# A change to a kernel

A Trainium2 kernel in Tile. Each change is traced through the code before it is run; then its result is given, and at the end why.

## The inputs

From the reference program:

~~~python
D_MODEL = 1024
BATCH = 1
SEQ = 2048
DEPTH = 1
D_MIX = D_MODEL
CONV_CH = D_MIX // 2
CONV_GROUPS = 8
CONV_WIDTH = 31
SB_HEADS = 8
SB_HEAD_DIM = 64
SB_WIDTH = SB_HEADS * SB_HEAD_DIM
Q_BLOCK = 128
D_FF = int(math.ceil((8 * D_MODEL / 3) / 256) * 256)
IN_COLS = 2 * CONV_CH + 3 * SB_WIDTH
EPS = 1e-6
kernel_name = "hymba_conformer_stickbreaking_sandwich"
_drawn_inputs = setup_inputs
def setup_inputs(seed: int = 0) -> dict:
    key = jax.random.key(seed)
    ks = jax.random.split(key, 16)
    nrm = jax.random.normal
    def gain(k, shape):
        return 1.0 + 0.05 * nrm(k, shape, jnp.float32)
    return {
        "x": nrm(ks[0], (BATCH, SEQ, D_MODEL), jnp.float32),
        "g_pre_mix": gain(ks[1], (DEPTH, D_MODEL)),
        "w_in": nrm(ks[2], (DEPTH, D_MODEL, IN_COLS), jnp.float32) * D_MODEL ** -0.5,
        "conv_w": nrm(ks[3], (DEPTH, CONV_WIDTH, 1, CONV_CH), jnp.float32) * CONV_WIDTH ** -0.5,
        "conv_b": 0.02 * nrm(ks[4], (DEPTH, CONV_CH), jnp.float32),
        "conv_ln_g": gain(ks[5], (DEPTH, CONV_CH)),
        "conv_ln_b": 0.02 * nrm(ks[6], (DEPTH, CONV_CH), jnp.float32),
        "attn_norm_g": gain(ks[7], (DEPTH, SB_HEADS, SB_HEAD_DIM)),
        "w_out": nrm(ks[8], (DEPTH, D_MIX, D_MODEL), jnp.float32) * D_MIX ** -0.5,
        "g_post_mix": gain(ks[9], (DEPTH, D_MODEL)),
        "g_pre_ffn": gain(ks[10], (DEPTH, D_MODEL)),
        "w_gate": nrm(ks[11], (DEPTH, D_MODEL, D_FF), jnp.float32) * D_MODEL ** -0.5,
        "w_up": nrm(ks[12], (DEPTH, D_MODEL, D_FF), jnp.float32) * D_MODEL ** -0.5,
        "w_down": nrm(ks[13], (DEPTH, D_FF, D_MODEL), jnp.float32) * D_FF ** -0.5,
        "g_post_ffn": gain(ks[14], (DEPTH, D_MODEL)),
    }
def setup_inputs(seed=0):
    import zlib
    import numpy as np
    out = dict(_drawn_inputs(seed))
    spreads = {}
    factors = {'conv_b': 3.474, 'conv_ln_b': 6.38}
    for name, (base, spread) in spreads.items():
        noise = np.random.default_rng([zlib.crc32(name.encode()), seed]).standard_normal(out[name].shape)
        drawn = base * np.exp(spread * noise) if base else spread * noise
        out[name] = __import__('jax').numpy.asarray(drawn.astype(out[name].dtype))
    for name, factor in factors.items():
        out[name] = (out[name] * factor).astype(out[name].dtype)
    return out
~~~

## The kernel

This version passes the check below. Parts that the changes do not touch are left out, as marked.

~~~python
from contextlib import ExitStack
from itertools import cycle
import concourse.bass as bass
import concourse.tile as tile
from concourse import mybir
from concourse.masks import make_identity
from concourse._compat import with_exitstack
F32 = mybir.dt.float32
F32R = mybir.dt.float32r
BF16 = mybir.dt.bfloat16
AF = mybir.ActivationFunctionType
ALU = mybir.AluOpType
AX = mybir.AxisListType
PSUM = bass.MemoryType.PSUM
DRAM = bass.MemoryType.DRAM
P = 128
S = 2048
D = 1024
KT = D // P
CH = 512
CB = CH // P
NH = 8
DH = 64
FF = 2816
NF = FF // P
G = 512
NG = S // G
TT = G // P
CW = 31
PAD = CW - 1
EPS = 1e-6
NEG = -1e30
NOM = 4
NA = 6
PLAN = (
    ("prep", 0, 6, ("scaled", 0, 0, 0)),
    ("gv", 0, 44),
    ("qkv", 0, 66, ("stats", 1, 1, 1), ("turned", 1, 8, 1)),
    ("prep", 1, 6),
    ("qkv", 1, 66),
    ("gv", 1, 44, ("stats", 2, 0, 1)),
    ("mix", 0, 0),
    ("out", 0, 48, ("turned", 2, 3, 1)),
    ("prep", 2, 6),
    ("qkv", 2, 66, ("residual", 0, 1, 3)),
    ("gv", 2, 44, ("stats", 3, 0, 1)),
    ("mix", 1, 0),
    ("out", 1, 48, ("turned", 3, 3, 1)),
    ("prep", 3, 6),
    ("qkv", 3, 66, ("residual", 1, 1, 3)),
    ("gv", 3, 44, ("hscaled", 0, 4, 0)),
    ("fprep", 0, 6),
    ("c11", 0, 120, ("hscaled", 1, 1, 0), ("tprep", 0, 4, 4)),
    ("mix", 2, 0),
    ("out", 2, 48),
    ("residual", 2, 0),
    ("hscaled", 2, 0),
    ("fprep", 2, 6),
    ("c11", 2, 120),
)
ATTN = ((100, 0.0), (842, 1.0))
TAPS = ((18, 0.0), (185, 0.168), (228, 0.25), (240, 0.25), (380, 0.418), (392, 0.5), (400, 0.5), (535, 0.668),
        (555, 0.75), (690, 0.75), (838, 1.0))
SUMS = ((250, 0.0), (830, 1.0))
def at(line, pos):
    for (x0, y0), (x1, y1) in zip(line, line[1:]):
        if pos < x1:
            return y0 + (y1 - y0) * max(pos - x0, 0) / (x1 - x0)
    return line[-1][1]
LAG = 4
TAPLAG = 8
FOLD = 3
BACK = 5
class Side:
    def __init__(self, gen, scale=1.0, makes=()):
        self.gen = gen
        self.makes = set(makes)
        self.scale = scale
        self.pos = 0.0
        self.wait = None
        self.over = False
    def step(self):
        if self.over or (self.wait is not None and not self.wait()):
            return False
        self.wait = None
        try:
            r = next(self.gen)
        except StopIteration:
            self.over = True
            return False
        if callable(r):
            self.wait = r
        else:
            self.pos += r * self.scale
        return True
    def reach(self, pos):
        while self.pos < pos and self.step():
            pass
def beside(main, total, sides):
    starts = [sd.pos for sd, _ in sides]
    now = 0.0
    for r in main:
        if callable(r):
            while not r():
                if not any([sd.step() for sd, _ in sides if r.lacks() & sd.makes]):
                    raise RuntimeError("nothing can go on")
            continue
        now += r / total
        for (sd, end), p0 in zip(sides, starts):
            sd.reach(p0 + (end - p0) * min(now, 1.0))
        yield r
@with_exitstack
def layer_kernel(ctx: ExitStack, tc: tile.TileContext, x, xT, g_pre_mix, w_in, conv_w, conv_b, ln_g, ln_b,
                 attn_g, w_out, g_post_mix, g_pre_ffn, w_gate, w_up, w_down, g_post_ffn, out):
    nc = tc.nc
    cp = ctx.enter_context(tc.tile_pool(name="consts", bufs=1))
    dp = ctx.enter_context(tc.tile_pool(name="scratch", bufs=1, space=DRAM))
    wp = ctx.enter_context(tc.tile_pool(name="weights", bufs=2))
    rp = ctx.enter_context(tc.tile_pool(name="rows", bufs=3))
    sp = ctx.enter_context(tc.tile_pool(name="small", bufs=2))
    mm = ctx.enter_context(tc.tile_pool(name="mm", bufs=2, space=PSUM))
    idr = cp.tile([P, P], F32R, name="idr")
    id32 = idr.bitcast(F32)
    nhalf = cp.tile([P, 8], F32, name="nhalf")
    nc.gpsimd.memset(nhalf, -0.5)
    rstd1 = cp.tile([P, S // P], F32, name="rstd1")
    rstd2 = cp.tile([P, S // P], F32, name="rstd2")
    hd = [dp.tile([P, D], F32, name=f"hd{t}") for t in range(S // P)]
    waiting = []
    def const(pool, name, src, shape):
        t = pool.tile(shape, F32, name=name)
        waiting.append((t, src))
        return t
    def load_consts(n):
        for t, src in waiting[:n]:
            nc.sync.dma_start(t, src)
        del waiting[:n]
    gpm = const(cp, "gpm", g_pre_mix, [P, KT])
    def bank(name):
        return mm.tile([P, G], F32, tag="mm", name=name)
    def ev(name, dt=F32, n=G):
        return rp.tile([P, n], dt, tag="ev", name=name, bufs=4)
    def row(name):
        return rp.tile([P, D], F32, tag="row", name=name, bufs=4)
    def gain(src):
        t = rp.tile([P, D], F32, tag="gain", name="gain", bufs=1)
        nc.sync.dma_start(t, src.partition_broadcast(P))
        return t
    def rstd_of(dst, ss, n, tag="ms"):
        w = dst.shape[-1]
        m = sp.tile([P, 8], F32, tag=tag, name=tag, bufs=4)
        nc.gpsimd.tensor_scalar(m[:, 0:w], ss, 1.0 / n, EPS, ALU.mult, ALU.add)
        nc.gpsimd.tensor_tensor(dst, m[:, 0:w], nhalf[:, 0:w], ALU.pow)
    def rms_of(dst, src):
        ss = sp.tile([P, 1], F32, tag="ss", name="ss", bufs=4)
        nc.scalar.activation(ev("junk", BF16, D), src, AF.Square, accum_out=ss)
        rstd_of(dst, ss, D)
    kept = {}
    def load_w(w, dst=None):
        src, n = w
        H = wp.tile([P, D], F32R, tag="wH", name="wH", bufs=3) if dst is None else dst[0]
        L = wp.tile([P, D], F32R, tag="wL", name="wL", bufs=3) if dst is None else dst[1]
        key = id(src), n
        if key in kept:
            for t, k in zip((H, L), kept[key]):
                nc.sync.dma_start(t.bitcast(F32), k)
            return H, L
        raw = wp.tile([P, D], F32, tag="raw", name="raw")
        nc.sync.dma_start(raw, src[n])
        nc.scalar.activation(H, raw, AF.Copy)
        nc.gpsimd.tensor_tensor(L, raw, H.bitcast(F32), ALU.subtract)
        kept[key] = [dp.tile([P, D], F32, name=f"w{i}_{len(kept)}") for i in "HL"]
        for t, k in zip((H, L), kept[key]):
            nc.sync.dma_start(k, t.bitcast(F32))
        return H, L
    class Weights:
        def __init__(self, srcs, ahead=2):
            self.srcs = list(srcs)
            self.tiles = []
            self.n = 0
            self.ahead = ahead
        def next(self):
            while len(self.tiles) < min(self.n + 1 + self.ahead, len(self.srcs)):
                self.tiles.append(load_w(self.srcs[len(self.tiles)]))
            self.n += 1
            return self.tiles[self.n - 1]
    def split(ps, H, L):
        nc.scalar.activation(H, ps, AF.Copy)
        nc.vector.tensor_tensor(L, ps, H.bitcast(F32), ALU.subtract)
    def dense(pss, WH, WL, aH, aL):
        for k in range(KT):
            kc = slice(k * P, (k + 1) * P)
            for t, ps in enumerate(pss):
                nc.tensor.matmul(ps, WL[:, kc], aH[t](k), start=k == 0, stop=False)
            for t, ps in enumerate(pss):
                nc.tensor.matmul(ps, WH[:, kc], aH[t](k), start=False, stop=False)
            for t, ps in enumerate(pss):
                nc.tensor.matmul(ps, WH[:, kc], aL[t](k), start=False, stop=k == KT - 1)
    def to_col(rows, k, Hs, Ls, g, banks=bank):
        ps = banks("tps")
        for t in range(TT):
            nc.tensor.transpose(ps[:, t * P:(t + 1) * P], rows[t][:, k * P:(k + 1) * P], id32)
        H = Hs[k // 4][:, k % 4, :]
        nc.scalar.activation(H, ps, AF.Copy, scale=g[:, k:k + 1])
        nc.vector.scalar_tensor_tensor(Ls[k // 4][:, k % 4, :], ps, g[:, k:k + 1], H.bitcast(F32), ALU.mult,
                                       ALU.subtract)
    A = ExitStack()
    M = ExitStack()
    cm = M.enter_context(tc.tile_pool(name="mixed", bufs=1, side="right"))
    cc = ctx.enter_context(tc.tile_pool(name="mixconsts", bufs=1))
    xp = ctx.enter_context(tc.tile_pool(name="acts", bufs=1))
    C = ExitStack()
    fup = C.enter_context(tc.tile_pool(name="sums", bufs=1))
    vp = C.enter_context(tc.tile_pool(name="conv", bufs=1))
    ap = A.enter_context(tc.tile_pool(name="attn", bufs=2))
    pp = A.enter_context(tc.tile_pool(name="psum", bufs=2, space=PSUM))
    cw = const(cc, "cw", conv_w, [P, CB, CW])
    cb_ = const(cc, "cbias", conv_b, [P, CB])
    lng = const(cc, "lng", ln_g.partition_broadcast(P), [P, CH])
    lnb = const(cc, "lnb", ln_b.partition_broadcast(P), [P, CH])
    ag = const(cc, "ag", attn_g, [P, CB])
    gpf = const(cc, "gpf", g_pre_ffn, [P, KT])
    ident = ev("ident")[:, 0:P]
    make_identity(nc, ident)
    nc.vector.tensor_copy(idr, ident)
    msk = cc.tile([P, P], F32, name="msk")
# ... lines 227 to 229 left out
    one = cc.tile([P, 1], F32, name="one")
    nc.gpsimd.memset(one, 1.0)
    gl = []
    for c in range(CB):
        t = vp.tile([P, PAD + G], F32, name=f"glu{c}")
        nc.gpsimd.memset(t[:, 0:PAD], 0.0)
        gl.append(t)
    qd = {}
    kd = {}
    vd = {}
    for g in range(NG):
        for h in range(NH):
            qd[h, g] = dp.tile([2, DH, G], F32R, name=f"qd{h}_{g}")
            kd[h, g] = dp.tile([P, G], F32R, name=f"kd{h}_{g}")
        for p in range(CB):
            vd[p, g] = dp.tile([P, 2, G], F32R, name=f"vd{p}_{g}")
    done = set()
    class need:
        def __init__(self, *what):
            self.what = what
        def __call__(self):
            return all(w in done for w in self.what)
        def lacks(self):
            return {w[0] for w in self.what if w not in done}
    xs = {}
    rows = {}
    def scaled(T):
        r = row("xrow")
        nc.sync.dma_start(r, x[T * P:(T + 1) * P, :])
        rs = sp.tile([P, 1], F32, tag="rs", name="rs", bufs=4)
        rms_of(rs, r)
        nc.vector.tensor_scalar(r, r, rs, None, ALU.mult)
        rows[T] = r
    rbs = {}
    def stats(T):
        r = row("xrow")
        nc.sync.dma_start(r, x[T * P:(T + 1) * P, :])
        rms_of(rstd1[:, T:T + 1], r)
        done.add(("stats", T))
    def turned(T):
        g, kp = divmod(T, TT)
        if kp == 0:
            assert need(*[("stats", g * TT + t) for t in range(TT)])()
            ps = bank("tps")
            for t in range(TT):
                q = g * TT + t
                nc.tensor.transpose(ps[:, t * P:(t + 1) * P], rstd1[:, q:q + 1].to_broadcast([P, P]), id32)
            rb = fup.tile([P, G], F32, tag="rb", name="rb")
            nc.scalar.activation(rb, ps, AF.Copy)
            rbs[g] = rb
        r = row("xcol").rearrange("p (i t) -> p i t", i=2)
        nc.sync.dma_start(r, xT[g, kp])
        for i in range(2):
            nc.gpsimd.tensor_tensor(r[:, i, :], r[:, i, :], rbs[g], ALU.mult)
        rows["x", T] = r
    def hscaled(T):
        assert ("h", T) in done
        r = row("hrow")
        nc.sync.dma_start(r, hd[T])
        nc.vector.tensor_scalar(r, r, rstd2[:, T:T + 1], None, ALU.mult)
        rows["h", T] = r
    def cols(rs, tiles, g, banks=bank):
        for k in range(KT):
            to_col(rs, k, *tiles, g, banks)
            yield 1
    def prep(g):
        xs[g] = xtiles()
        if g == 0:
            idle = cycle(("z", "at"))
            yield from cols([rows[t] for t in range(TT)], xs[g], gpm,
                            lambda name: pp.tile([P, G], F32, tag=next(idle), name=name))
            return
        Hs, Ls = xs[g]
        for k in range(KT):
            r = rows["x", g * TT + k // 2][:, k % 2, :]
            H = Hs[k // 4][:, k % 4, :]
            nc.scalar.activation(H, r, AF.Copy, scale=gpm[:, k:k + 1])
            nc.vector.scalar_tensor_tensor(Ls[k // 4][:, k % 4, :], r, gpm[:, k:k + 1], H.bitcast(F32), ALU.mult,
                                           ALU.subtract)
            yield 1
    def xtiles():
        Hs, Ls = [], []
        for hf in range(2):
            H = xp.tile([P, 4, G], F32R, tag="xH", name="xH", bufs=2)
            L = xp.tile([P, 4, G], F32R, tag="xL", name="xL", bufs=2)
            Hs.append(H)
            Ls.append(L)
        return Hs, Ls
    base = {"val": 0, "gate": CB, "q": 2 * CB, "k": 3 * CB, "v": 4 * CB}
    def inproj(g, order):
        Hs, Ls = xs[g]
        aH = [lambda k: Hs[k // 4][:, k % 4, :]]
        aL = [lambda k: Ls[k // 4][:, k % 4, :]]
        wts = Weights([(w_in, base[kind] + c) for kind, c in order])
        sg = None
        later = None
        for kind, c in order:
            ps = bank("inps")
            dense([ps], *wts.next(), aH, aL)
            if later is not None:
                later()
                later = None
            if kind == "gate":
                sg = ev("sg")
                nc.scalar.activation(sg, ps, AF.Sigmoid)
            elif kind == "val":
                if g > 0:
                    yield need(("taps", g - 1, c))
                    nc.gpsimd.tensor_copy(gl[c][:, 0:PAD], gl[c][:, G:G + PAD])
                nc.vector.tensor_tensor(gl[c][:, PAD:PAD + G], ps, sg, ALU.mult)
            elif kind == "v":
                vs = ev("vs")
                nc.scalar.activation(vs, ps, AF.Copy)
                def later(c=c, vs=vs):
                    pt = bank("vps").rearrange("p (t h d) -> p t h d", t=TT, h=2)
                    for t in range(TT):
                        nc.tensor.transpose(pt[:, t, :, :].rearrange("p h d -> p (h d)"), vs[:, t * P:(t + 1) * P],
                                            id32)
                    for h in range(2):
                        vt = ev("vt", F32R)
                        v4 = vt.rearrange("p (t l d) -> p t l d", t=TT, l=2)
                        split(pt[:, :, h, :], v4[:, :, 0, :], v4[:, :, 1, :])
                        nc.sync.dma_start(vd[c, g][:, h, :].bitcast(F32), vt.bitcast(F32))
                    done.add(("v", g, c))
            else:
                H = ev("qkH", F32R)
                L = ev("qkL", F32R)
                split(ps, H, L)
                for h in range(2):
                    hp = slice(h * DH, (h + 1) * DH)
                    if kind == "q":
                        dsts = (qd[2 * c + h, g][0], qd[2 * c + h, g][1])
                    else:
                        dsts = (kd[2 * c + h, g][0:DH, :], kd[2 * c + h, g][DH:P, :])
                    nc.sync.dma_start(dsts[0].bitcast(F32), H[hp, :].bitcast(F32))
                    nc.sync.dma_start(dsts[1].bitcast(F32), L[hp, :].bitcast(F32))
            if kind != "v":
                done.add((kind, g, c))
            yield 1
        if later is not None:
            later()
    conv = {}
    def taps(g):
        if g > 0:
            yield need(("mix", g - 1))
        acc = vp.tile([P, CB, G], F32, tag="acc", name="acc", bufs=1)
        conv[g] = acc
        for c in range(CB):
            yield need(("val", g, c))
            a = pp.tile([P, G], F32, tag="cv", name="cv", bufs=1)
            tc.keep_in_program_order(
                nc.vector.tensor_scalar(a, gl[c][:, 0:G], cw[:, c, 0:1], cb_[:, c:c + 1], ALU.mult, ALU.add))
            yield 1
            for k in range(1, CW):
                to = acc[:, c, :] if k == CW - 1 else a
                tc.keep_in_program_order(
                    nc.vector.scalar_tensor_tensor(to, gl[c][:, k:k + G], cw[:, c, k:k + 1], a, ALU.mult, ALU.add))
                yield 1
            done.add(("taps", g, c))
        for _ in range(TAPLAG):
            yield 3
        yield from convnorm(g)
    def convnorm(g):
        acc = conv[g]
        for t in range(TT):
            ts_ = slice(t * P, (t + 1) * P)
            ps = bank("lps")
            for c in range(CB):
                nc.tensor.transpose(ps[:, c * P:(c + 1) * P], acc[:, c, ts_], id32)
            y = vp.tile([P, CH], F32, tag="cy", name="cy", bufs=1)
            nc.scalar.activation(y, ps, AF.Copy)
            st = sp.tile([P, 6], F32, tag="st", name="st")
            nc.vector.bn_stats(st, y)
            mv = sp.tile([P, 3], F32, tag="mv", name="mv")
            nc.vector.bn_aggr(mv[:, 0:2], st)
            rstd_of(mv[:, 2:3], mv[:, 1:2], 1, "msc")
            nc.vector.scalar_tensor_tensor(y, y, mv[:, 0:1], lng, ALU.subtract, ALU.mult)
            nc.vector.scalar_tensor_tensor(y, y, mv[:, 2:3], lnb, ALU.mult, ALU.add)
            s = vp.tile([P, CH], F32, tag="cs", name="cs", bufs=1)
            nc.scalar.activation(s, y, AF.Sigmoid)
            nc.gpsimd.tensor_tensor(s, y, s, ALU.mult)
            for _ in range(LAG):
                yield 3
            pt = bank("cps").rearrange("p (c t) -> p c t", c=CB)
            for c in range(CB):
                nc.tensor.transpose(pt[:, c, :], s[:, c * P:(c + 1) * P], id32)
            nc.scalar.activation(acc[:, :, ts_], pt, AF.Copy)
        done.add(("conv", g))
    mc = {}
    def mix(g, tiles=None):
        yield need(("conv", g), ("attn", g))
        Hs, Ls = xtiles() if tiles is None else tiles()
        mc[g] = (Hs, Ls)
        for k in range(KT):
            m = conv[g][:, k, :] if k < CB else ma[g, k - CB]
            H = Hs[k // CB][:, k % CB, :]
            nc.scalar.activation(H, m, AF.Copy)
            nc.vector.tensor_tensor(Ls[k // CB][:, k % CB, :], m, H.bitcast(F32), ALU.subtract)
        done.add(("mix", g))
        yield 1
    ma = {}
    def attn(g):
        heads = {}
        def begin(h):
            QH = ap.tile([P, G], F32R, tag="QH", name="QH")
            QL = ap.tile([P, G], F32R, tag="QL", name="QL")
            for i in range(2):
                hp = slice(i * DH, (i + 1) * DH)
                nc.sync.dma_start(QH[hp, :].bitcast(F32), qd[h, g][0].bitcast(F32))
                nc.sync.dma_start(QL[hp, :].bitcast(F32), qd[h, g][1].bitcast(F32))
            return dict(QH=QH, QL=QL, prev=[one] * TT, o=None)
        def fetch(h, c):
            K = ap.tile([P, G], F32R, tag="K", name="K")
            V = ap.tile([P, G], F32R, tag="V", name="V")
            nc.sync.dma_start(K.bitcast(F32), kd[h, c].bitcast(F32))
            nc.sync.dma_start(V.bitcast(F32), vd[h // 2, c][:, h % 2, :].bitcast(F32))
            return dict(h=h, c=c, K=K, V=V, A=[])
        def scores(u, j):
            hd_ = heads[u["h"]]
            diag = u["c"] == g
            w = (j + 1) * P if diag else G
            K = u["K"]
            z = pp.tile([P, G], F32, tag="z", name="z")
            js = slice(j * P, (j + 1) * P)
            nc.tensor.matmul(z[:, 0:w], hd_["QL"][:, js], K[:, 0:w], start=True, stop=False)
            nc.tensor.matmul(z[:, 0:w], hd_["QH"][:, js], K[:, 0:w], start=False, stop=True)
            if diag:
                nc.vector.tensor_tensor(z[:, w - P:w], z[:, w - P:w], msk, ALU.add)
            om = ap.tile([P, G + 1], F32, tag="om", name="om", bufs=NOM)
            nc.gpsimd.tensor_copy(om[:, G:G + 1], hd_["prev"][j])
            nc.scalar.activation(om[:, G - w:G], z[:, 0:w], AF.Sigmoid, scale=-0.125)
            a = ap.tile([P, G], F32, tag="A", name="A", bufs=NA)
            nc.scalar.activation(a[:, 0:w], z[:, 0:w], AF.Sigmoid, scale=0.125)
            r = om[:, G - w:G + 1][:, ::-1]
            nc.vector.tensor_tensor_scan(r, r, z[:, 0:1].to_broadcast([P, w + 1]), one, ALU.mult, ALU.bypass)
            nc.gpsimd.tensor_tensor(a[:, 0:w], a[:, 0:w], om[:, G - w + 1:G + 1], ALU.mult)
            pv = sp.tile([P, 1], F32, tag="pv", name="pv", bufs=8)
            nc.gpsimd.tensor_copy(pv, om[:, G - w:G - w + 1])
            hd_["prev"][j] = pv
            u["A"].append(a)
            return w
        def values(u, b):
            hd_ = heads[u["h"]]
            diag = u["c"] == g
            if hd_["o"] is None:
                hd_["o"] = pp.tile([P, G], F32, tag="o", name="o", bufs=1)
            o = hd_["o"]
            q0 = b * P if diag else 0
            pt = pp.tile([P, G], F32, tag="at", name="at")
            for j in range(q0 // P, TT):
                nc.tensor.transpose(pt[:, j * P:(j + 1) * P], u["A"][j][:, b * P:(b + 1) * P], id32)
            TH = ap.tile([P, G], F32R, tag="TH", name="TH")
            TL = ap.tile([P, G], F32R, tag="TL", name="TL")
            split(pt[:, q0:G], TH[:, q0:G], TL[:, q0:G])
            vb = u["V"][:, b * P:(b + 1) * P]
            nc.tensor.matmul(o[:, q0:G], vb, TH[:, q0:G], start=diag and b == 0, stop=False)
            nc.tensor.matmul(o[:, q0:G], vb, TL[:, q0:G], start=False, stop=u["c"] == 0 and b == TT - 1)
            return G - q0
        pair = {}
        def fold_halves(h):
            p = h // 2
            if h % 2 == 0:
                ot = ap.tile([P, TT, 2, DH], F32, tag="ot", name="ot", bufs=1)
                pair[p] = ot
            ot = pair[p]
            oT = heads[h]["oT"]
            pf = pp.tile([P, TT, 2, DH], F32, tag="at", name="pf")
            for j in range(TT):
                nc.tensor.transpose(pf[:, j, :, :].rearrange("p l d -> p (l d)"), oT[:, j * P:(j + 1) * P], id32)
            nc.vector.tensor_reduce(ot[:, :, h % 2, :], pf.rearrange("p t l d -> p t d l"), AX.X, ALU.add)
            if h % 2 == 1:
                o3 = ot.rearrange("p t h d -> p (t h) d")
                sq = ap.tile([P, 2 * TT, DH], F32, tag="oT", name="sq", bufs=1)
                nc.scalar.activation(sq, o3, AF.Square)
                ss = sp.tile([P, 2, 8], F32, tag="ss8", name="ss8")
                nc.vector.tensor_reduce(ss[:, 0, :], sq, AX.X, ALU.add)
                rstd_of(ss[:, 1, :], ss[:, 0, :], DH, "msa")
                nc.vector.tensor_tensor(o3, o3, ss[:, 1, :].unsqueeze(2).to_broadcast([P, 2 * TT, DH]), ALU.mult)
        def back(h):
            p = h // 2
            ot = pair[p]
            pt = pp.tile([P, G], F32, tag="at", name="po")
            for j in range(TT):
                nc.tensor.transpose(pt[:, j * P:(j + 1) * P], ot[:, j, :, :].rearrange("p h d -> p (h d)"), id32)
            m = cm.tile([P, G], F32, tag=f"ma{p}", name="ma", bufs=2)
            nc.scalar.activation(m, pt, AF.Copy, scale=ag[:, p:p + 1])
            ma[g, p] = m
        units = [(h, c) for h in range(NH) for c in range(g, -1, -1)]
        last = None
        later = []
        for n in range(len(units) + 1):
            u = None
            if n < len(units):
                h, c = units[n]
                if c == g:
                    yield need(("q", g, h // 2), ("k", g, h // 2), ("v", g, h // 2))
                    heads[h] = begin(h)
                u = fetch(h, c)
            for i in range(TT):
                w = 0
                if u is not None:
                    w += scores(u, i)
                if last is not None:
                    w += values(last, i)
                later = [(k - 1, fn, a) for k, fn, a in later]
                while later and later[0][0] <= 0:
                    _, fn, a = later.pop(0)
                    if fn is back and g > 1:
                        yield need(("mix", g - 2))
                    fn(a)
                yield w
            if last is not None and last["c"] == 0:
                h = last["h"]
                oT = ap.tile([P, G], F32, tag="oT", name="oT", bufs=1)
                nc.scalar.activation(oT, heads[h]["o"], AF.Copy)
                heads[h]["oT"] = oT
                later.append((FOLD, fold_halves, h))
                if h % 2:
                    later.append((BACK, back, h))
            last = u
        for _, fn, a in later:
            if fn is back and g > 1:
                yield need(("mix", g - 2))
            fn(a)
        done.add(("attn", g))
    ys = {}
    def outproj(g, rows_, n=2):
        Hs, Ls = mc[g]
        wts = Weights([(w_out, n) for n in range(KT)])
        for e in range(2):
            es = slice(e * G, (e + 1) * G)
            for kp in range(0, CB, n):
                ws = [wts.next() for _ in range(n)]
                for t in range(TT):
                    us = slice(t * P, (t + 1) * P)
                    ps = bank("ops")
                    for i in range(2 * n):
                        k = 2 * kp + i
                        H, L = (h[k // CB][:, k % CB, us] for h in (Hs, Ls))
                        WH, WL = (m[:, i % 2 * G:(i % 2 + 1) * G] for m in ws[i // 2])
# ... lines 570 to 572 left out
                    if kp == 0:
                        nc.scalar.activation(rows_[t][:, es], ps, AF.Copy)
                    else:
                        nc.vector.tensor_tensor(rows_[t][:, es], ps, rows_[t][:, es], ALU.add)
                    if t % 2 or n == 1 and t == TT - 1:
# ... lines 578 to 580 left out
    def big():
        t = [cm.tile([P, 2, D], F32, tag="big", name="big", bufs=2) for _ in range(2)]
        return [t[i // 2][:, i % 2, :] for i in range(TT)]
    gpo = []
    def residual(T, keep=False):
# ... lines 586 to 588 left out
        y = ys[g][t]
        r = [ev("xr2") for _ in range(2)]
        for e in range(2):
            nc.sync.dma_start(r[e], x[T * P:(T + 1) * P, e * G:(e + 1) * G])
        rs = sp.tile([P, 1], F32, tag="rs", name="rs", bufs=4)
# ... lines 594 to 601 left out
        if keep:
            nc.scalar.activation(y, y, AF.Copy, scale=rstd2[:, T:T + 1])
            rows["h", T] = y
    HF = NF // 2
    add, sub, mult = ALU.add, ALU.subtract, ALU.mult
    W = (w_gate, w_up)
    def two(t):
        return t[:, 0:G], t[:, G:2 * G]
    def four(t):
        return [t[:, i, :] for i in range(4)]
    def f32(t):
        return t.bitcast(F32)
    def matmul(ps, a, b, **flags):
        return nc.tensor.matmul(ps, a, b, skip_group_check=True, **flags)
    stored = {}
    def store(t, *key, eng=nc.sync):
        stored[key] = dp.tile([P, t.shape[-1]], F32, name="_".join(str(k) for k in key))
        eng.dma_start(stored[key], t)
    fx = {}
    def ffn_in(g):
        Hs, Ls = fx[g] = xtiles()
        for k in range(KT):
            to_col([rows["h", g * TT + t] for t in range(TT)], k, Hs, Ls, gpf)
            for i, ts in enumerate((Hs, Ls)):
                store(f32(ts[k // 4][:, k % 4, :]), "fx", g, k, i)
            yield 1
    def c11(g):
        Hs, Ls = fx[g]
        wts = Weights([(w, j) for j in range(HF) for w in W], 1)
        for j in range(HF):
            ws = [wts.next(), wts.next()]
            pss = [bank("c11") for _ in W]
            for hf in range(2):
                for i, ps in enumerate(pss):
                    WH, WL = ws[i]
                    for k in range(4):
# ... lines 638 to 640 left out
                        matmul(ps, WH[:, kc], Ls[hf][:, k, :], start=False, stop=k == 3)
                    c = ev("c")
                    nc.scalar.activation(c, ps, AF.Copy)
                    store(c, "c11", g, i, j, hf, eng=nc.scalar)
                    yield 0.5
    def sums():
        def piece(w, j, e):
            t = fup.tile([P, G], F32, tag="sum", name="sum", bufs=3)
            nc.sync.dma_start(t, w[j][:, e * G:(e + 1) * G])
            return t
        late = []
        def combine(c, a, b, op, *key):
            nc.gpsimd.tensor_tensor(c, a, b, op)
            late.append((c, *key))
        def flush(n):
            while len(late) > n:
                store(*late.pop(0))
# ... lines 658 to 686 left out
    def input_sums(g, k, tmp):
        def turn(k, name):
            ps = bank(name)
            for t in range(TT):
                nc.tensor.transpose(ps[:, t * P:(t + 1) * P], rows["h", (g + 1) * TT + t][:, k * P:(k + 1) * P], id32)
            return ps
        def piece(k, i):
            t = ev("piece")
            nc.sync.dma_start(t, stored["fx", g, k, i])
            return t
        def halves(n, t):
            H, L = ev("bH", F32R), ev("bL", F32R)
            nc.scalar.activation(H, t, AF.Copy)
            nc.vector.tensor_tensor(L, t, f32(H), sub)
            store(f32(H), "B", g, n, k, 0)
            store(f32(L), "B", g, n, k, 1)
        lo, hi = gpf[:, k:k + 1], gpf[:, k + 4:k + 5]
        t1, b22, t3 = tmp
        p12, p22 = turn(k, "b12"), turn(k + 4, "b22")
        nc.scalar.activation(b22, p22, AF.Copy, scale=hi)
        nc.vector.scalar_tensor_tensor(t1, p12, lo, piece(k, 0), mult, sub)
        nc.vector.scalar_tensor_tensor(t3, p12, lo, b22, mult, sub)
# ... lines 709 to 718 left out
    def tprep(T):
        g, k = divmod(T, TT)
        if k == 0:
            t = cm.tile([P, 2, D], F32, tag="big", name="tmp", bufs=2)
            tmp_[:] = [t[:, i // 2, i % 2 * G:(i % 2 + 1) * G] for i in range(3)]
        input_sums(g, k, tmp_)
    qkv = [(kind, c) for c in range(CB) for kind in ("q", "k", "v")]
    gv = [(kind, c) for c in range(CB) for kind in ("gate", "val")]
    def chain(gens):
        for gen in gens:
            yield from gen
    attn_s = Side(chain(attn(g) for g in range(NG)), 1 / (2 * NH * P * sum(16 * g + 10 for g in range(NG))), ("attn",))
    taps_s = Side(chain(taps(g) for g in range(NG)), 1 / (NG * (CB * CW + 3 * (TAPLAG + LAG * TT))), ("taps", "conv"))
    sums_s = Side(sums(), 1 / (15 * HF))
    fns = {"prep": (prep, 8), "qkv": (lambda g: inproj(g, qkv), 12), "gv": (lambda g: inproj(g, gv), 8),
           "out": (lambda g: outproj(g, big()), 8), "mix": (mix, 1), "fprep": (ffn_in, 8), "c11": (c11, 2 * HF)}
    def each(fn):
        def gen(g):
            for t in range(TT):
                fn(g * TT + t)
                yield 1
        return gen
    fns["residual"], fns["hscaled"] = (each(residual), TT), (each(hscaled), TT)
    quick = {"scaled": scaled, "stats": stats, "turned": turned, "hscaled": hscaled, "residual": residual,
             "tprep": tprep}
    sides = ((attn_s, ATTN), (taps_s, TAPS), (sums_s, SUMS))
    pos = 0
    for name, g, cost, *mid in PLAN:
# ... lines 747 to 752 left out
        def due(n):
            while todo and n >= todo[0][0]:
                _, _, f_, q = todo.pop(0)
                f_(q)
# ... lines 757 to 759 left out
        gen = fn(g)
        for r in beside(gen, total, [(sd, at(line, pos)) for sd, line in sides]):
            n += r
            due(n)
# ... lines 764 to 770 left out
    assert all(sd.over for sd, _ in sides)
    A.close()
    with ExitStack() as E:
        ep = E.enter_context(tc.tile_pool(name="late", bufs=1, reuse_waits="tile"))
        fb = E.enter_context(tc.tile_pool(name="fpsum", bufs=6, space=PSUM, reuse_waits="tile"))
        def gu(name):
            return fb.tile([P, G], F32, tag="gu", name=name)
        def operand(*slots, dt=F32R):
            return [pool.tile([P, 4, G], dt, tag=tag, name=f"{tag}_", bufs=2 if pool is xp else 1)
                    for pool, tag in slots]
        e = [(ep, f"e{i}") for i in range(6)]
        x2 = [(xp, "xH"), (xp, "xL")]
        def late():
            ts = operand(*e[0:4])
            return ts[0:2], ts[2:4]
        for _ in mix(NG - 1, late):
            pass
        for r in gen:
# ... lines 789 to 791 left out
        free = [t[:, 0:G] for t in gl] + [vp.tile([P, CH], F32, tag=n, name=n, bufs=1) for n in ("cy", "cs")]
        free += four(vp.tile([P, CB, G], F32, tag="acc", name="accf", bufs=1))
        free += [fup.tile([P, G], F32, tag="rb", name="rbf")]
        free += [fup.tile([P, G], F32, tag="sum", name="sumf", bufs=3) for _ in range(3)]
# ... lines 796 to 798 left out
        def product(ps, n, A, B, start):
            (AH, AL), (BH, BL) = A[n], B[n]
            for k in range(4):
                kc = slice(k * P, (k + 1) * P)
                for a, b, first, last in ((AL, BH, k == 0, False), (AH, BH, False, False), (AH, BL, False, k == 3)):
                    tc.keep_in_program_order(
                        matmul(ps, a[:, kc], b[:, k, :], start=start and first, stop=last))
        def operands(g, slots):
            B = {}
            for n, sl in slots:
                B[n] = operand(*sl)
                for i, t in enumerate(B[n]):
                    for k in range(4):
                        nc.sync.dma_start(f32(t[:, k, :]), stored["B", g, n, k, i])
            return B
        def weights(i, j, A):
# ... lines 815 to 817 left out
            for ns in ((6, 5), (7, 3)):
                r = wp.tile([P, D], F32, tag="raw", name="raw")
# ... lines 820 to 822 left out
            h = rp.tile([P, D], F32R, tag="row", name="a22h", bufs=4)
            H, L = two(h)
            nc.scalar.activation(H, ra[:, 0:G], AF.Copy)
            nc.vector.tensor_tensor(L, ra[:, 0:G], f32(H), sub)
            A[4] = H, L
            for r, ns in raws:
                yield
                H = wp.tile([P, D], F32R, tag="wH", name="wH", bufs=3)
                L = wp.tile([P, D], F32R, tag="wL", name="wL", bufs=3)
                nc.scalar.activation(H, r, AF.Copy)
                nc.gpsimd.tensor_tensor(L, r, f32(H), sub)
                A[ns[0]], A[ns[1]] = zip(two(H), two(L))
        u = {}
        def gated(at, c):
            s = next(gs)
            nc.scalar.activation(s, c, AF.Sigmoid)
            nc.vector.tensor_tensor(s, c, s, mult)
            u[at] = s
        def times_up(at, c):
            nc.vector.tensor_tensor(u[at], c, u[at], mult)
        def hidden(g, j):
            a11, a12, a21, a22 = u[1, 1], u[2, 1], u[1, 2], u[2, 2]
            s1, s2, s4 = (next(us) for _ in range(3))
            nc.vector.tensor_tensor(s1, a21, a22, add)
            nc.vector.tensor_tensor(s2, s1, a11, sub)
            nc.vector.tensor_tensor(a21, a21, a11, sub)
            nc.vector.tensor_tensor(s4, a12, s2, sub)
            late.extend((t, "u", g, n, j)
                        for n, t in ((1, a11), (4, a22), (7, a21), (2, a12), (5, s1), (6, s2), (3, s4)))
        late = []
        def flush(n):
            for _ in range(min(n, len(late))):
                store(*late.pop(0))
        blocks = [(i, j) for j in range(HF) for i in range(2)]
        def five(g, B, todo):
            NB = len(blocks)
            class Block:
                def __init__(self, n):
                    self.n = n
                    self.i, self.j = blocks[n]
                    self.A = {}
                    self.ahead = weights(*blocks[n], self.A)
                    next(self.ahead)
                    self.s1 = next(s1_)
                    nc.sync.dma_start(self.s1, stored["c11", g, self.i, self.j, 0])
                def mul(self, ps, n, start):
                    product(ps, n, self.A, B, start)
                    flush(2)
                def first(self):
                    self.b2 = gu("b2")
                    self.mul(self.b2, 6, True)
                    self.u2 = next(u_)
                    nc.vector.tensor_tensor(self.u2, self.b2, self.s1, add)
# ... lines 876 to 879 left out
            for n in range(NB):
                out = times_up if b.i else gated
                c = next(c_)
                nc.sync.dma_start(c, stored["c11", g, b.i, b.j, 1])
                b3 = gu("b3")
                b.mul(b3, 5, True)
                nxt = Block(n + 1) if n + 1 < NB else None
                out((1, 1), c)
                b.mul(b.b2, 7, False)
# ... lines 889 to 909 left out
        B = operands(0, [(6, x2), (5, x2), (7, e[4:6]), (3, e[0:2]), (4, e[2:4])])
        todo = {}
        tmp = []
        def tprep2(k):
            if k == 0:
                t = rp.tile([P, D], F32, tag="gain", name="tmp", bufs=1)
                tmp.extend([*two(t), free[15]])
            input_sums(NG - 2, k, tmp)
# ... lines 918 to 920 left out
        R = []
        B2 = {}
        def second():
            M.close()
            R.append(ctx.enter_context(tc.tile_pool(name="ffnt", bufs=1, side="right", reuse_waits="tile")))
            r = [(R[0], f"t{i}") for i in range(4)]
            B2.update(operands(NG - 2, [(6, r[0:2]), (5, r[2:4])]))
# ... lines 928 to 940 left out
        def fetch(g, n, j):
            w, t = next(wr), next(ur)
            plain = {1: (j, 0), 2: (j + HF, 0), 3: (j + HF, 1)}
            if n in plain:
                f, c = plain[n]
                nc.sync.dma_start(w, w_down[f][:, c * G:(c + 1) * G])
            else:
                nc.sync.dma_start(w, stored["wd", n, j])
            nc.sync.dma_start(t, stored["u", g, n, j])
            WH, WL, UH, UL = (next(r) for r in (wHr, wLr, uHr, uLr))
            nc.scalar.activation(WH, w, AF.Copy)
            nc.gpsimd.tensor_tensor(WL, w, f32(WH), sub)
            nc.scalar.activation(UH, t, AF.Copy)
            nc.vector.tensor_tensor(UL, t, f32(UH), sub)
            return WH, WL, UH, UL
        ss = {}
        def squares(T, c, t, eng=nc.gpsimd):
            g, q = T // (2 * TT), T % (2 * TT)
            if g not in ss:
                ss[g] = sp.tile([P, 2, 8], F32, tag="ss8", name="ss")
            nc.scalar.activation(junk, t, AF.Square, scale=D ** -0.5, accum_out=ss[g][:, c, q:q + 1])
            eng.tensor_tensor(t, t, gm[:, c * G:(c + 1) * G], mult)
        def finish(T, r, cs):
            ms = sp.tile([P, 1], F32, tag="msf", name="msf", bufs=4)
            g, q = T // (2 * TT), T % (2 * TT)
            nc.gpsimd.tensor_scalar(ms, ss[g][:, 0, q:q + 1], ss[g][:, 1, q:q + 1], EPS, add, add)
            rs = sp.tile([P, 1], F32, tag="rs", name="rs", bufs=4)
            nc.gpsimd.tensor_tensor(rs, ms, nhalf[:, 0:1], ALU.pow)
            for (c, t) in enumerate(cs):
                cs_ = slice(c * G, (c + 1) * G)
                nc.vector.scalar_tensor_tensor(r[:, cs_], t, rs, r[:, cs_], mult, add)
            nc.sync.dma_start(out[T * P:(T + 1) * P, :], r)
        LASTJ = 3
        slots = [(g, n, j) for g in (0, NG - 2) for n in (1, 2, 6, 7, 4, 5, 3) for j in range(HF)]
        got = []
        jobs = []
        new = cycle((lambda: [gu("dps") for _ in range(TT)],
                     lambda: [gu("dps"), gu("dps"), bank("dps"), bank("dps")]))
        pss = None
        def slot(i, t, ps):
            g, n, j = slots[i]
            WH, WL, UH, UL = got[i]
            tc_ = slice(t * P, (t + 1) * P)
            for a, b, first, last in ((UL, WH, n in (1, 6, 5) and j == 0, False), (UH, WH, False, False),
                                      (UH, WL, False, j == HF - 1)):
                tc.keep_in_program_order(matmul(ps, a[:, tc_], b, start=first, stop=last))
        for i, (g, n, j) in enumerate(slots):
            TA, TB = g * TT, (g + 1) * TT
# ... lines 989 to 996 left out
            if n in (5, 3) and j < TT:
                T, r = (TB + j, hrows[j]) if n == 5 else (TA + j, hrows[TT + j])
                nc.sync.dma_start(r, hd[T])
            if j == HF - 1:
                for t, ps in enumerate(pss):
                    if n == 1:
                        nc.scalar.activation(s1s[t], ps, AF.Copy)
                    elif n == 2:
                        nc.scalar.activation(c11s[t], ps, AF.Copy)
                        jobs.append((squares, TA + t, 0, c11s[t]))
                    elif n in (6, 7):
                        nc.vector.tensor_tensor((u2s if n == 6 else u3s)[t], ps, s1s[t], add)
                    elif n == 4:
                        nc.vector.tensor_tensor(s1s[t], ps, s1s[t], add)
                        jobs.append((squares, TB + t, 0, s1s[t]))
                    elif n == 5:
                        nc.vector.tensor_tensor(u3s[t], ps, u3s[t], add)
                        jobs.append((squares, TB + t, 1, u3s[t]))
                        jobs.append((finish, TB + t, hrows[t], (s1s[t], u3s[t])))
                    else:
                        if ending:
                            for m in range(LASTJ):
                                slot(i - LASTJ + 1 + m, t, ps)
                        nc.vector.tensor_tensor(u2s[t], ps, u2s[t], add)
                        if ending:
                            squares(TA + t, 1, u2s[t], nc.vector)
                            finish(TA + t, hrows[TT + t], (c11s[t], u2s[t]))
                        else:
                            jobs.append((squares, TA + t, 1, u2s[t]))
                            jobs.append((finish, TA + t, hrows[TT + t], (c11s[t], u2s[t])))
# ... lines 1027 to 1031 left out
def _layout(inputs):
    import numpy as np
    a = {k: np.asarray(v) for k, v in inputs.items()}
    def cols(w):
        w = w.reshape(KT, P, -1, P)
        return np.ascontiguousarray(w.transpose(2, 1, 0, 3)).reshape(-1, P, D)
    def halves(w):
        w = w.reshape(CB, 2, P, 2, G)
        return np.ascontiguousarray(w.transpose(3, 0, 2, 1, 4)).reshape(-1, P, D)
    def part(v):
        return np.ascontiguousarray(v.reshape(-1, P).T)
    return [
        ("x", a["x"].reshape(S, D)),
        ("xT", np.ascontiguousarray(a["x"].reshape(NG, G, CB, 2, P).transpose(0, 2, 4, 3, 1))),
        ("g_pre_mix", part(a["g_pre_mix"])),
        ("w_in", cols(a["w_in"])),
        ("conv_w", np.ascontiguousarray(a["conv_w"].reshape(CW, CB, P).transpose(2, 1, 0))),
        ("conv_b", part(a["conv_b"])),
        ("conv_ln_g", a["conv_ln_g"].reshape(CH)),
# ... lines 1051 to 1060 left out
def kernel(**inputs):
    import numpy as _np
    import concourse.bacc as _bacc
    import concourse.tile as _tile
    from concourse import mybir as _mybir
    from concourse.bass_utils import run_bass_kernel_spmd as _run
    nc = _bacc.Bacc("TRN2", target_bir_lowering=False, num_devices=1)
    arrays, args = {}, []
    for name, a in _layout(inputs):
        a = _np.ascontiguousarray(a)
        arrays[f"in_{name}_dram"] = a
        args.append(nc.dram_tensor(f"in_{name}_dram", a.shape, _mybir.dt.from_np(a.dtype), kind="ExternalInput").ap())
    args.append(nc.dram_tensor("out_0_dram", (S, D), _mybir.dt.float32, kind="ExternalOutput").ap())
# ... lines 1074 to 1078 left out
~~~

## The check

Each version is built for the chip and then run in the instruction-level simulator with its race detector on. The run must end, and the outputs must be finite and agree with the reference within bounds. A version can fail by a data race, a semaphore race, a deadlock, NaN or inf, wrong values, a read of memory that it has not written, or a refusal by the build. The simulator fills memory that was never written with NaN and refuses most reads of bytes that still belong to an earlier tile. Tile gives a tile its slot at its first write; tiles of one tag take their slots in the order in which the code first writes them, while other ready work may be reordered; a deadlock over slots is found when the kernel is built.

## Change 1, to the kernel above

~~~diff
--- before.py
+++ after.py
@@ -59,8 +59,7 @@
     ("c11", 2, 120),
 )
 ATTN = ((100, 0.0), (842, 1.0))
-TAPS = ((18, 0.0), (185, 0.168), (228, 0.25), (240, 0.25), (380, 0.418), (392, 0.5), (400, 0.5), (535, 0.668),
-        (555, 0.75), (690, 0.75), (838, 1.0))
+TAPS = ((18, 0.0), (183, 0.168), (347, 0.418), (511, 0.668), (838, 1.0))
 SUMS = ((250, 0.0), (830, 1.0))
 def at(line, pos):
     for (x0, y0), (x1, y1) in zip(line, line[1:]):
@@ -370,10 +369,8 @@
             later()
     conv = {}
     def taps(g):
-        if g > 0:
-            yield need(("mix", g - 1))
         acc = vp.tile([P, CB, G], F32, tag="acc", name="acc", bufs=1)
-        conv[g] = acc
+        conv[g] = dp.tile([P, CB, G], F32, name=f"conv{g}")
         for c in range(CB):
             yield need(("val", g, c))
             a = pp.tile([P, G], F32, tag="cv", name="cv", bufs=1)
@@ -388,9 +385,8 @@
             done.add(("taps", g, c))
         for _ in range(TAPLAG):
             yield 3
-        yield from convnorm(g)
-    def convnorm(g):
-        acc = conv[g]
+        yield from convnorm(g, acc)
+    def convnorm(g, acc):
         for t in range(TT):
             ts_ = slice(t * P, (t + 1) * P)
             ps = bank("lps")
@@ -413,7 +409,9 @@
             pt = bank("cps").rearrange("p (c t) -> p c t", c=CB)
             for c in range(CB):
                 nc.tensor.transpose(pt[:, c, :], s[:, c * P:(c + 1) * P], id32)
-            nc.scalar.activation(acc[:, :, ts_], pt, AF.Copy)
+            r = ev("cr").rearrange("p (c t) -> p c t", c=CB)
+            nc.scalar.activation(r, pt, AF.Copy)
+            nc.scalar.dma_start(conv[g][:, :, ts_], r)
         done.add(("conv", g))
     mc = {}
     def mix(g, tiles=None):
@@ -421,7 +419,11 @@
         Hs, Ls = xtiles() if tiles is None else tiles()
         mc[g] = (Hs, Ls)
         for k in range(KT):
-            m = conv[g][:, k, :] if k < CB else ma[g, k - CB]
+            if k < CB:
+                m = ev("m")
+                nc.sync.dma_start(m, conv[g][:, k, :])
+            else:
+                m = ma[g, k - CB]
             H = Hs[k // CB][:, k % CB, :]
             nc.scalar.activation(H, m, AF.Copy)
             nc.vector.tensor_tensor(Ls[k // CB][:, k % CB, :], m, H.bitcast(F32), ALU.subtract)
~~~

### Trace

1. The hunks, in order.
 - `TAPS`: new breakpoints, so the conv side advances at other points of `PLAN`.
 - `taps`: `need(("mix", g - 1))` goes. `conv[g]` becomes a DRAM tile `[P, CB, G]` named `conv{g}`. `acc` (pool `conv`, tag `acc`, bufs=1) stays as SBUF scratch.
 - `convnorm(g, acc)`: takes `acc` as an argument.
 - End of each `t`: the ACT copy of PSUM `pt` goes to `ev("cr")` (tag `ev`, 4 slots), then `nc.scalar.dma_start` to `conv[g][:, :, ts_]`.
 - `mix`: for `k < CB`, `m = ev("m")` is loaded by `nc.sync.dma_start` from `conv[g][:, k, :]`.

2. Shapes and legality. `ev("cr")` is [128, 512] F32, viewed as [128, 4, 128]; `pt` is [128, 4, 128]; `conv[g][:, :, ts_]` is [128, 4, 128]. `m` and `conv[g][:, k, :]` are both [128, 512]. ACT reads PSUM and writes SBUF, and the DMAs run SBUF to DRAM and back, on ACT and SP queues. The Trainium skill forbids DMA on PSUM (PSUM page). `ev` tiles are 2 KiB in an existing tag, so SBUF does not grow. This closes.

3. Is DRAM `conv[g]` written before it is read? Trips t=0..3 write columns 0..127, 128..255, 256..383 and 384..511 of all four `c`. `done.add(("conv", g))` follows t=3, and `mix` yields `need(("conv", g), ("attn", g))`. The reads therefore come later in code order, and Tile orders the DMAs by tile dependency. Each `g` has its own name, so no reuse happens. Closed.

4. Does dropping the mix wait hurt `acc`? The new `acc` is first written at k=30 of c=0 of group g+1. The last readers of the old one are the `lps` transposes of t=3 in `convnorm(g)`, earlier in code. `mix` no longer reads it. The later `accf` likewise waits only on those transposes. Closed.

5. Is `gl[c]` safe under the new pacing? A `val` of group g still yields `need(("taps", g - 1, c))`, and `taps` needs `("val", g, c)`. Plan positions: gv 1 starts at 188, where the line gives about 0.176, above 124/784=0.158, so taps 0 are done. gv 2 at 352 and gv 3 at 516 are past 0.408 and 0.658. `mix` 0 at 232 sees 0.243 and forces the rest to 0.25, which `beside` can do because `taps_s` makes `conv`. Closed.

6. New coupling: `convnorm` now takes a slot of tag `ev` after taking a bank of tag `mm` (2 slots). Which main generators hold `mm` banks over a yield and also use `ev`? `inproj` holds one bank at `yield need(("taps", g - 1, c))`, leaving one for `lps`/`cps`; `sg` occupies one of four `ev` slots. No cycle there.

7. `c11` does hold two: `pss = [bank("c11") for _ in W]` stands outside `for hf in range(2)`, and each (hf, i) ends with `c = ev("c")`, `nc.scalar.activation(c, ps, AF.Copy)`, `yield 0.5`. Thus after yield m with m mod 4 = 2 (hf=0, i=1), both banks are live: each is written and copied again in hf=1. The start flag is in left-out lines 638-640, but the printed `stop` matmul and the copy already touch the same tile in hf=1.

8. What if `convnorm` resumes at such a yield at `pt = bank("cps")`? The chain is:
 - `cps` transposes need an `mm` slot, so they wait for `ps0` or `ps1`;
 - `ps0` is released only after its hf=1 copy into the next `ev("c")`;
 - that `c` is later in code than `cr`, and tiles of one tag are first written in code order, so it waits for the first write of `cr`;
 - `cr` is written from `cps`.
 The circle is closed, whatever the number of free `ev` slots. `ps1` is the same, as its hf=1 copy is later still. Before the change the copy went to `acc[:, :, ts_]`, which already had its slot, so `c11` could go ahead and free a bank.

9. Does a resume fall there? Work in units of 1/784 (per group 124 taps + 24 + 48 = 196). Per group the `cps` steps run from unit offsets 160, 172, 184 and 196. `c11` has 44 yields, and `beside` interpolates linearly from the starting position to `at(line, pos)`. This takes `total` as the 22 of `fns` and `pos` as the end of the entry; both are set in left-out lines.

10. First `c11`, plan 566 to 686. The line at 566 gives 0.7238, or 567.5 units; steps of 3 stop at 570. The end is 0.8457, or 663.0 units, so the target is 570 + 2.114m. `cps` t=2 runs from 576: m=3 (576.3), where `ps0` is already free. `cps` t=3 runs from 588: m=9 (589.0), where only `ps0` is live. Neither is m mod 4 = 2; this entry passes.

11. Last `c11`, plan 740 to 860. The line at 740 gives 0.9005, or 705.99 units; position 706. The end is 784, so the target is 706 + 1.7727m. Group 3 starts at 588, with `cps` steps from 748, 760, 772 and 784.
 - 748: m=24, mod 0, both banks free.
 - 760: m=31, mod 3, one free.
 - 772: m=37 gives 771.6, not enough; m=38 gives 773.4. 38 mod 4 = 2: j=9, hf=0, i=1 just ended and both banks are live.
 - 784 is left to the drain in left-out lines.
 A start of 705 or 707 units also gives m=38, so the hit does not hang on rounding.

12. Does something printed free a bank at m=38? `sums_s` and `attn_s` take no part in releasing `ps0`; only the hf=1 copy does. The printed `tprep` entries, which use both `mm` and `ev`, start at 4 with step argument 4; with n growing by 0.5, n=4 is m=8, a boundary where both banks are free. Nothing comparable holds `convnorm` to such boundaries.

13. `mix`: `m` is loaded, copied to H and subtracted with no yield while holding an `mm` bank; four `ev` slots rotate over trips k=0..3. The last call, `mix(NG - 1, late)`, runs after `A.close()`, while `rp` and the DRAM pool are still open. Closed.

14. Weighing: data flow, shapes and DRAM ordering hold. The fault found is the slot circle `cps` → bank → `c` → `cr` → `cps` in the last `c11`, found when the kernel is built. It rests on pacing set partly by left-out lines (747-770), which leaves some doubt. The forecast is a deadlock.

Verdict before the run: it deadlocks (chance of passing: 27 in 100).

### Result

The version deadlocked.

~~~text
DeadlockException: Deadlock detected!
Tile raw_17318 (needed by I-17319, InstDMACopy from kernel.py::823) is waiting for a slot of tag 'raw' (without tag= or offset=, a tile's tag is its name) of pool 'weights' (bufs=2); all of that tag's slots are held by raw_17270, raw_17273.
Tile accf_17213 (needed by I-17328, InstActivation from kernel.py::840) is waiting for a slot of tag 'acc' of pool 'conv' (bufs=1); all of that tag's slots are held by acc_11652.
Tile xH__17218 (needed by I-17220, InstDMACopy from kernel.py::814) is waiting for a slot of tag 'xH' of pool 'acts' (bufs=2); all of that tag's slots are held by xH_14713, xH_14715.
Tile xL__17219 (needed by I-17224, InstDMACopy from kernel.py::814) is waiting for a slot of tag 'xL' of pool 'acts' (bufs=2); all of that tag's slots are held by xL_14714, xL_14716.
Tile a22h_17566 (needed by I-17567, InstActivation from kernel.py::827) is waiting for a slot of tag 'row' of pool 'rows' (bufs=4); all of that tag's slots are held by a22_17558, a22h_17276, a22h_17324, a22h_17444.
Tile cps_16631 (needed by I-16632, InstMatmult from kernel.py::411) is waiting for a slot of tag 'mm' of pool 'mm' (bufs=2); all of that tag's slots are held by c11_16569, c11_16570.
Tile wL_16960 (needed by I-16962, InstDMACopy from kernel.py::165) is waiting for a slot of tag 'wL' (without tag= or offset=, a tile's tag is its name) of pool 'weights' (bufs=3); all of that tag's slots are held by wL_16566, wL_16739, wL_16956.
Tile wH_16959 (needed by I-16961, InstDMACopy from kernel.py::165) is waiting for a slot of tag 'wH' (without tag= or offset=, a tile's tag is its name) of pool 'weights' (bufs=3); all of that tag's slots are held by wH_16565, wH_16738, wH_16955.
Tile e1__17249 (needed by I-17254, InstDMACopy from kernel.py::814) is waiting for a slot of tag 'e1' of pool 'late' (bufs=1); all of that tag's slots are held by e1__16926.
[cut]
~~~

## Trying a fix

Steps 8 and 11 found it. The line for `cps_16631` says that tag `mm` is held by `c11_16569` and `c11_16570`. A repair has to take `cr` out of tag `ev`; `y` already has its slot and is dead after `s` is made.

~~~diff
--- before.py
+++ after.py
@@ -410,5 +410,5 @@
             for c in range(CB):
                 nc.tensor.transpose(pt[:, c, :], s[:, c * P:(c + 1) * P], id32)
-            r = ev("cr").rearrange("p (c t) -> p c t", c=CB)
+            r = y.rearrange("p (c t) -> p c t", c=CB)
             nc.scalar.activation(r, pt, AF.Copy)
             nc.scalar.dma_start(conv[g][:, :, ts_], r)
~~~

The copy out of `cps` no longer needs a slot of `ev`, so the hf=1 copies of `c11` can free a bank first. Tile orders the overwrite of `y` after its last read by the product into `s`, and the next `cy` tile after the DMA. No space is added; 512 values fit. The remaining risk is a second circle through the DRAM round trip or `m` in tag `ev`, hidden by the cut message. A pass is likely. Chance of passing: 85 in 100.

The patched version passed the check.

The run confirms that the build no longer meets the circle; the patched version was not run on a chip. The patch cures the fault for the check and keeps the DRAM round trip. It adds an order: the next trip's copy into `cy` waits for this trip's DMA. "A repair has to take `cr` out of tag `ev`" is too strong: letting `c11` yield only where both banks are free would also break this circle, though that was not run.

## Why change 1 failed

The rule that decides the case stands with the check: tiles of one tag are first written in the order in which the code writes them. It puts the `c` that would free a bank behind the added tile, even while slots of `ev` are free. Before the change the copy went to `acc[:, :, ts_]`, which already had its slot, so the `c` that would free a bank did not have to wait for `convnorm`.

On a chip. The build stops while the instructions are being ordered, so no program exists and nothing reaches a chip.

The trace in hindsight. Steps 7, 8 and 11 decided it, and they hold. Recounted: 4 × (124 + 72) = 784; 0.9005 × 784 gives 706; 706 + 1.7727 × 37 = 771.6 and × 38 = 773.4; 38 mod 4 = 2. Steps 9 to 12 rested on left-out lines for `total`, `pos` and the scheduling of side entries; the message settles that two `c11` banks were live, though it gives no m. Its printed part has no line for tag `ev`, so that link of the circle rests on the rule and on the patch, which changes only where the copy goes. The patched version passed, so no second fault that the check can see was hidden behind the first.

To carry over. When a result is redirected from a buffer that already has its slot into a shared rotating tag, list what the producer still waits for, and check whether its holders need a later tile of that same tag. Do this at every yield where interleaved generators can hold all the slots of a tag that the producer waits for, in PSUM or in SBUF.
